# A change to a kernel

A Trainium2 kernel in Tile for eight cores. Each change is traced through the code before it is run; then its result is given, and at the end why.

## The inputs

From the reference program:

~~~python
D_MODEL = 1024
BATCH = 1
SEQ = 512
DEPTH = 2
N_MIXERS = 2
N_A_LAYERS = (DEPTH + 1) // 2
N_B_LAYERS = DEPTH // 2
CONV_KERNEL = 31
POOL_WINDOWS = (2, 4, 8, 16)
N_POOL_GROUPS = len(POOL_WINDOWS)
POOL_GROUP_DIM = D_MODEL // N_POOL_GROUPS
D_FF = ((8 * D_MODEL // 3 + 127) // 128) * 128
FFN_CONV_KERNEL = 3
RMS_EPS = 1e-6
LN_EPS = 1e-5
kernel_name = "hybrid_conformerconv_msnpool_convffn"
_drawn_inputs = setup_float32
def setup_float32(seed: int = 0) -> dict:
    key = jax.random.key(0)
    ks = jax.random.split(key, 24)
    f32 = jnp.float32
    D, G, Cg = D_MODEL, N_POOL_GROUPS, POOL_GROUP_DIM
    nrm = lambda k, shape, sc: jax.random.normal(k, shape, f32) * sc
    gain = lambda k, shape: 1.0 + 0.05 * jax.random.normal(k, shape, f32)
    return {
        "x": jax.random.normal(ks[0], (BATCH, SEQ, D), f32),
        "norm_mix": gain(ks[1], (DEPTH, D)),
        "norm_ffn": gain(ks[2], (DEPTH, D)),
        "conv_w_pw1": nrm(ks[3], (N_A_LAYERS, D, 2 * D), D ** -0.5),
        "conv_b_pw1": nrm(ks[4], (N_A_LAYERS, 2 * D), 0.02),
        "conv_w_dw": nrm(ks[5], (N_A_LAYERS, CONV_KERNEL, D), CONV_KERNEL ** -0.5),
        "conv_b_dw": nrm(ks[6], (N_A_LAYERS, D), 0.02),
        "conv_ln_g": gain(ks[7], (N_A_LAYERS, D)),
        "conv_ln_b": nrm(ks[8], (N_A_LAYERS, D), 0.02),
        "conv_w_pw2": nrm(ks[9], (N_A_LAYERS, D, D), D ** -0.5),
        "conv_b_pw2": nrm(ks[10], (N_A_LAYERS, D), 0.02),
        "pool_w": nrm(ks[11], (N_B_LAYERS, G, Cg, Cg), Cg ** -0.5),
        "pool_b": nrm(ks[12], (N_B_LAYERS, D), 0.02),
        "pool_scale": gain(ks[13], (N_B_LAYERS, D)),
        "ffn_w_up": nrm(ks[14], (DEPTH, D, 2 * D_FF), D ** -0.5),
        "ffn_w_dw": nrm(ks[15], (DEPTH, FFN_CONV_KERNEL, D_FF), FFN_CONV_KERNEL ** -0.5),
        "ffn_b_dw": nrm(ks[16], (DEPTH, D_FF), 0.02),
        "ffn_w_down": nrm(ks[17], (DEPTH, D_FF, D), D_FF ** -0.5),
        "final_norm": gain(ks[18], (D,)),
    }
def setup_float32(seed=0):
    import zlib
    import numpy as np
    out = dict(_drawn_inputs(seed))
    spreads = {}
    factors = {'conv_b_pw1': 4.253,
     'conv_ln_b': 5.035,
     'conv_b_pw2': 3.193,
     'pool_b': 4.289,
     'ffn_b_dw': 4.644}
    for name, (base, spread) in spreads.items():
        noise = np.random.default_rng([zlib.crc32(name.encode()), seed]).standard_normal(out[name].shape)
        drawn = base * np.exp(spread * noise) if base else spread * noise
        out[name] = __import__('jax').numpy.asarray(drawn.astype(out[name].dtype))
    for name, factor in factors.items():
        out[name] = (out[name] * factor).astype(out[name].dtype)
    return out
def setup_inputs():
    return {k: jnp.asarray(v).astype(jnp.bfloat16) for k, v in setup_float32(0).items()}
~~~

## The kernel

This version passes the check below.

~~~python
from concourse import mybir
import concourse.bass as bass
BF = mybir.dt.bfloat16
F32 = mybir.dt.float32
I32 = mybir.dt.int32
ALU = mybir.AluOpType
ACT = mybir.ActivationFunctionType
NCH = 2
D = 1024
S = 512
P = 128
KT = 8
FFC = 352
MT = [(0, 128), (128, 128), (256, 96)]
TW = S // NCH
TS = TW // 8
HALO = 16
RMS_EPS = 1e-6
LN_EPS = 1e-5
WINS = (2, 4, 8, 16)
ALL = ("core_a", "core_b", "hbm")
def input_shard_spec():
    return {
        "conv_w_dw": (None, None, ALL),
        "conv_b_dw": (None, ALL),
        "ffn_w_dw": (None, None, ALL),
        "ffn_b_dw": (None, ALL),
        "ffn_w_down": (None, ALL, None),
    }
def kernel(tc, ins, outs):
    nc = tc.nc
    out = outs[0]
    x = ins["x"]
    pid = nc.partition_id()
    with (
        tc.sbuf_pool(name="w", bufs=1) as wp,
        tc.sbuf_pool(name="a", bufs=1) as ap_,
        tc.sbuf_pool(name="t", bufs=2) as tp,
        tc.psum_pool(name="pu", bufs=4) as pu,
        tc.psum_pool(name="pd", bufs=2) as pd,
        tc.psum_pool(name="pt", bufs=2) as pt,
    ):
        xo = wp.tile([NCH * TS, D], BF, name="xo")
        for c in range(NCH):
            nc.sync.dma_start(out=xo[c * TS:(c + 1) * TS, :], in_=x[0, bass.ds(pid * TS + c * TW, TS), :])
        pa = wp.tile([P, P], BF, name="pa")
        nc.vector.memset(pa[:], 0.0)
        nc.scalar.dma_start(out=pa[0:16, :], in_=ins["norm_mix"].rearrange("l (k p) -> (l k) p", p=P))
        nc.scalar.dma_start(out=pa[16:47, :], in_=ins["conv_w_dw"][0])
        nc.gpsimd.dma_start(out=pa[47:48, :], in_=ins["conv_b_dw"][0:1, :])
        nc.gpsimd.dma_start(out=pa[48:49, :], in_=ins["conv_b_pw1"][0:1, bass.ds(pid * P, P)])
        nc.gpsimd.dma_start(out=pa[49:50, :], in_=ins["conv_b_pw1"][0:1, bass.ds(pid * P + D, P)])
        w1 = wp.tile([P, KT, 2, P], BF, name="w1")
        for h in range(2):
            nc.sync.dma_start(
                out=w1[:, :, h, :],
                in_=ins["conv_w_pw1"][0, :, bass.ds(pid * P + h * D, P)].rearrange("(k p) e -> p k e", p=P))
        pb = wp.tile([P, P], BF, name="pb")
        nc.vector.memset(pb[:], 0.0)
        r8 = lambda n: ins[n].rearrange("l (k p) -> (l k) p", p=P)
        for i, n in enumerate(["conv_ln_g", "conv_ln_b", "conv_b_pw2", "pool_b", "pool_scale"]):
            nc.scalar.dma_start(out=pb[8 * i:8 * i + 8, :], in_=r8(n))
        nc.scalar.dma_start(out=pb[40:56, :], in_=r8("norm_ffn"))
        nc.scalar.dma_start(out=pb[56:64, :], in_=ins["final_norm"].rearrange("(k p) -> k p", p=P))
        fw = ins["ffn_w_dw"]
        fb = ins["ffn_b_dw"]
        for m, (m0, mw) in enumerate(MT):
            nc.scalar.dma_start(out=pb[64 + 8 * m:70 + 8 * m, 0:mw], in_=fw[:, :, m0:m0 + mw].rearrange("l t f -> (l t) f"))
            nc.scalar.dma_start(out=pb[70 + 8 * m:72 + 8 * m, 0:mw], in_=fb[:, m0:m0 + mw])
        w2 = wp.tile([P, KT, D], BF, name="w2")
        nc.sync.dma_start(out=w2[:], in_=ins["conv_w_pw2"][0].rearrange("(k p) e -> p k e", p=P))
        wup, wdn = [], []
        for l in range(2):
            wu = wp.tile([P, KT, 2, FFC], BF, name=f"wup{l}")
            wd = wp.tile([P, 3, D], BF, name=f"wdn{l}")
            wup.append(wu)
            wdn.append(wd)
        def load_ffn(l):
            for h in range(2):
                nc.sync.dma_start(
                    out=wup[l][:, :, h, :],
                    in_=ins["ffn_w_up"][l, :, bass.ds(pid * FFC + h * 2816, FFC)].rearrange("(k p) f -> p k f", p=P))
            for m, (m0, mw) in enumerate(MT):
                nc.sync.dma_start(out=wdn[l][0:mw, m, :], in_=ins["ffn_w_down"][l, m0:m0 + mw, :])
        load_ffn(0)
        pw = wp.tile([P, 4, 2, 256], BF, name="pw")
        nc.sync.dma_start(out=pw[:], in_=ins["pool_w"][0].rearrange("g (k p) e -> p g k e", p=P))
        load_ffn(1)
        ident = wp.tile([P, P], BF, name="ident")
        nc.gpsimd.memset(ident[:], 1.0)
        nc.gpsimd.affine_select(out=ident[:], in_=ident[:], compare_op=ALU.is_equal, fill=0.0, base=0,
                                pattern=[[-1, P]], channel_multiplier=1)
        ones = wp.tile([P, P], BF, name="ones")
        nc.vector.memset(ones[:], 1.0 / D)
        ict = wp.tile([P, 4, 2 * TS], F32, name="ict")
        for g, w in enumerate(WINS):
            nc.vector.memset(ict[:, g, :], 1.0 / w)
            for t in range(w - 1):
                nc.vector.memset(ict[:, g, t:t + 1], 1.0 / (t + 1))
        def params(src, name):
            ps = pt.tile([P, P], BF, name="pst")
            nc.tensor.transpose(ps[:], src[:], ident[:])
            o = wp.tile([P, P], F32, name=name)
            nc.vector.tensor_copy(o[:], ps[:])
            return o
        prA = params(pa, "prA")
        gmix = [prA[:, 0:8], prA[:, 8:16]]
        wdw = prA[:, 16:47]
        bdw = prA[:, 47:48]
        b1h = wp.tile([P, 2], F32, name="b1h")
        nc.vector.tensor_scalar(b1h[:], prA[:, 48:50], 0.5, None, ALU.mult)
        def bc(col, w):
            return col.unsqueeze(2).to_broadcast([P, KT, w])
        def bk(row, w, k=KT):
            return row.unsqueeze(1).to_broadcast([P, k, w])
        def meansq(sq, w):
            ps = pt.tile([P, w], F32, name="pst")
            for k in range(KT):
                nc.tensor.matmul(ps[:], ones[:], sq[:, k, :], start=(k == 0), stop=(k == KT - 1))
            return ps
        def rnorm(xt, gcol, w, odt, name):
            sq = tp.tile([P, KT, w], BF, name="sq")
            nc.scalar.activation(sq[:], xt, ACT.Square)
            ps = meansq(sq, w)
            xg = tp.tile([P, KT, w], F32, name="xg")
            nc.vector.tensor_tensor(xg[:], xt, bc(gcol, w), ALU.mult)
            r = rsqrt(ps, RMS_EPS, w)
            h = tp.tile([P, KT, w], odt, name=name)
            nc.vector.tensor_tensor(h[:], xg[:], bk(r[:], w), ALU.mult)
            return h
        def rsqrt(ps, eps, w):
            v = tp.tile([P, w], F32, name="rv")
            nc.vector.tensor_scalar(v[:], ps[:], eps, None, ALU.add)
            y = tp.tile([P, w], F32, name="ry")
            yi = y[:].bitcast(I32)
            nc.vector.tensor_scalar(yi, v[:].bitcast(I32), 1, None, ALU.logical_shift_right)
            nc.vector.tensor_scalar(yi, yi, -1.0, float(0x5F3759DF), ALU.mult, ALU.add)
            a = tp.tile([P, w], F32, name="ra")
            for _ in range(2):
                nc.vector.tensor_tensor(a[:], y[:], y[:], ALU.mult)
                nc.vector.scalar_tensor_tensor(a[:], a[:], -0.5, v[:], ALU.mult, ALU.mult)
                nc.vector.scalar_tensor_tensor(y[:], a[:], 1.5, y[:], ALU.add, ALU.mult)
            return y
        H0 = [ap_.tile([P, 8, KT, TS], BF, name=f"H0_{c}") for c in range(NCH)]
        U = [ap_.tile([P, 8, TS], BF, name=f"U_{c}") for c in range(NCH)]
        H1 = [[ap_.tile([P, 8, KT, TS], BF, name=f"H1_{l}_{c}") for c in range(NCH)] for l in range(2)]
        NPC = 2
        MPP = KT // NPC
        WD = [TS + HALO, TS]
        RCV = [[[ap_.tile([P, 8, MPP, WD[l]], BF, name=f"rcv{l}_{c}_{q}") for q in range(NPC)]
                for c in range(NCH)] for l in range(2)]
        Y = [ap_.tile([P, 8, 256], BF, name=f"Y_{c}") for c in range(NCH)]
        allb = [t[:] for t in H0 + U + H1[0] + H1[1] + Y] + [t[:] for l in RCV for c in l for t in c]
        nsem = NCH * (1 + 1 + 2 + 2 * NPC + 1)
        with tc.collective(replica_groups=[list(range(8))], shared_outs=allb, sems=nsem) as cc:
            sems = list(cc.sems)
            def send(dst, src, **kw):
                s = sems.pop()
                inc = cc.remote_dma_broadcast_einops(dst, src, remote_sem=s, **kw)
                cc.wait_inc(s, inc, acquire=[dst])
            AG = "R p (k t) -> S p R (k t)"
            def allgather(dst, h):
                send(dst[:].rearrange("p r k t -> p r (k t)"), h[:].rearrange("p k t -> p (k t)"),
                     repeat="R p f -> S p R f")
            xT = ap_.tile([P, KT, NCH * TS], F32, name="xT")
            ps = pt.tile([P, KT, NCH * TS], BF, name="pst")
            for k in range(KT):
                nc.tensor.transpose(ps[:, k, :], xo[:, k * P:(k + 1) * P], ident[0:NCH * TS, 0:NCH * TS])
            nc.vector.tensor_copy(xT[:], ps[:])
            for c in range(NCH):
                h = rnorm(xT[:, :, c * TS:(c + 1) * TS], gmix[0], TS, BF, "h")
                allgather(H0[c], h)
            prB = params(pb, "prB")
            lng, lnb, b2, plb, pls = [prB[:, 8 * i:8 * i + 8] for i in range(5)]
            gffn = [prB[:, 40:48], prB[:, 48:56]]
            gfin = prB[:, 56:64]
            fdw = [[[prB[:, 64 + 8 * m + 3 * l + t:65 + 8 * m + 3 * l + t] for t in range(3)] for m in range(3)] for l in range(2)]
            fdb = [[prB[:, 70 + 8 * m + l:71 + 8 * m + l] for m in range(3)] for l in range(2)]
            diag = wp.tile([P, 31, P], BF, name="diag")
            for k in range(31):
                nc.vector.tensor_scalar(diag[:, k, :], ident[:], wdw[:, k:k + 1], None, ALU.mult)
            sb = wp.tile([P, KT], F32, name="sb")
            nc.vector.tensor_tensor(sb[:], plb, pls, ALU.mult)
            xb = ap_.tile([P, KT, NCH * TS], F32, name="xb")
            nc.vector.tensor_tensor(xb[:], xT[:], bc(b2, NCH * TS), ALU.add)
            ub = ap_.tile([P, 30 + S], BF, name="ub")
            nc.vector.memset(ub[:, 0:30], 0.0)
            def conv_a(c):
                pa_ = pu.tile([P, TW], F32, name="up")
                pg = pu.tile([P, TW], F32, name="up")
                for h, pp in enumerate((pa_, pg)):
                    for k in range(KT):
                        nc.tensor.matmul(pp[:], w1[:, k, h, :], H0[c][:, :, k, :], start=(k == 0), stop=(k == KT - 1))
                ah = tp.tile([P, TW], F32, name="ah")
                nc.scalar.activation(ah[:], pa_[:], ACT.Identity, bias=b1h[:, 0:1], scale=0.5)
                th = tp.tile([P, TW], F32, name="th")
                nc.scalar.activation(th[:], pg[:], ACT.Tanh, bias=b1h[:, 1:2], scale=0.5)
                nc.vector.scalar_tensor_tensor(ub[:, 30 + c * TW:30 + (c + 1) * TW], th[:], 1.0, ah[:], ALU.add, ALU.mult)
                pc = pd.tile([P, TW], F32, name="dn")
                for k in range(31):
                    nc.tensor.matmul(pc[:], diag[:, k, :], ub[:, c * TW + k:c * TW + k + TW], start=(k == 0), stop=(k == 30))
                v = tp.tile([P, TW], BF, name="v")
                nc.scalar.activation(v[:], pc[:], ACT.Identity, bias=bdw)
                send(U[c][:], v[:].rearrange("p (s t) -> p s t", s=8), rearrange="R p S t -> S p R t")
            x1 = [ap_.tile([P, KT, TS + HALO], F32, name=f"x1_{c}") for c in range(NCH)]
            def conv_b(c):
                u = U[c]
                mean = meansq(u, TS)
                dl = tp.tile([P, KT, TS], F32, name="dl")
                nc.vector.tensor_tensor(dl[:], u[:], bk(mean[:], TS), ALU.subtract)
                sq = tp.tile([P, KT, TS], BF, name="sq")
                nc.scalar.activation(sq[:], dl[:], ACT.Square)
                ps = meansq(sq, TS)
                nc.vector.tensor_tensor(dl[:], dl[:], bc(lng, TS), ALU.mult)
                r = rsqrt(ps, LN_EPS, TS)
                nc.vector.tensor_tensor(dl[:], dl[:], bk(r[:], TS), ALU.mult)
                nc.vector.tensor_tensor(dl[:], dl[:], bc(lnb, TS), ALU.add)
                vv = tp.tile([P, KT, TS], BF, name="vv")
                nc.scalar.activation(vv[:], dl[:], ACT.Silu)
                po = pt.tile([P, KT, TS], F32, name="pst")
                for m in range(KT):
                    for k in range(KT):
                        nc.tensor.matmul(po[:, m, :], w2[:, k, m * P:(m + 1) * P], vv[:, k, :], start=(k == 0), stop=(k == KT - 1))
                nc.vector.memset(x1[c][:, :, 0:HALO], 0.0)
                nc.vector.tensor_tensor(x1[c][:, :, HALO:], po[:], xb[:, :, c * TS:(c + 1) * TS], ALU.add)
                h = rnorm(x1[c][:, :, HALO:], gffn[0], TS, BF, "h")
                allgather(H1[0][c], h)
            acts = [ap_.tile([P, 3, 2 + S], BF, name=f"act{l}") for l in range(2)]
            for l in range(2):
                nc.vector.memset(acts[l][:, :, 0:2], 0.0)
            snds = {}
            def ffn(l, c, xres):
                H = H1[l][c]
                act = acts[l]
                hid = tp.tile([P, 3, TW], BF, name="hid")
                o = 2 + c * TW
                for m, (m0, mw) in enumerate(MT):
                    pA = pu.tile([P, TW], F32, name="up")
                    pG = pu.tile([P, TW], F32, name="up")
                    for h, pp in enumerate((pA, pG)):
                        for k in range(KT):
                            nc.tensor.matmul(pp[0:mw, :], wup[l][:, k, h, m0:m0 + mw], H[:, :, k, :],
                                             start=(k == 0), stop=(k == KT - 1))
                    nc.scalar.activation(act[0:mw, m, o:o + TW], pA[0:mw, :], ACT.Identity)
                    t0 = tp.tile([P, TW], F32, name="t0")
                    nc.vector.tensor_scalar(t0[0:mw, :], act[0:mw, m, o:o + TW], fdw[l][m][2][0:mw], fdb[l][m][0:mw], ALU.mult, ALU.add)
                    nc.vector.scalar_tensor_tensor(t0[0:mw, :], act[0:mw, m, o - 1:o - 1 + TW], fdw[l][m][1][0:mw], t0[0:mw, :], ALU.mult, ALU.add)
                    nc.vector.scalar_tensor_tensor(t0[0:mw, :], act[0:mw, m, o - 2:o - 2 + TW], fdw[l][m][0][0:mw], t0[0:mw, :], ALU.mult, ALU.add)
                    sg = tp.tile([P, TW], F32, name="sg")
                    nc.scalar.activation(sg[0:mw, :], t0[0:mw, :], ACT.Silu)
                    nc.vector.tensor_tensor(hid[0:mw, m, :], pG[0:mw, :], sg[0:mw, :], ALU.mult)
                W = WD[l]
                hl = W - TS
                snd = tp.tile([P, 9, KT, W], BF, name=f"snd{l}")
                snds[l, c] = snd
                if hl:
                    if c == 0:
                        nc.vector.memset(snd[:, 0, :, 0:hl], 0.0)
                    else:
                        nc.vector.tensor_copy(snd[:, 0, :, 0:hl], snds[l, c - 1][:, 8, :, 0:hl])
                mp = 512 // TW
                for q in range(NPC):
                    for mm in range(q * MPP, (q + 1) * MPP, mp):
                        pq = pd.tile([P, mp, TW], F32, name="dn")
                        for j in range(mp):
                            for k, (m0, mw) in enumerate(MT):
                                nc.tensor.matmul(pq[:, j, :], wdn[l][0:mw, k, (mm + j) * P:(mm + j + 1) * P], hid[0:mw, k, :],
                                                 start=(k == 0), stop=(k == 2))
                        src = pq[:].rearrange("p m (s t) -> p s m t", s=8)
                        nc.scalar.copy(snd[:, 0:8, mm:mm + mp, hl:], src)
                        if hl:
                            nc.vector.tensor_copy(snd[:, 1:9, mm:mm + mp, 0:hl], src[:, :, :, TS - hl:])
                    if hl:
                        tgt = snd[:, bass.ds(pid + 1, 1), q * MPP:(q + 1) * MPP, 0:hl].squeeze(1)
                        nc.vector.tensor_tensor(tgt, tgt, xres[:, q * MPP:(q + 1) * MPP, TS:TS + hl], ALU.add)
                    send(RCV[l][c][q][:], snd[:, 0:8, q * MPP:(q + 1) * MPP, :], rearrange="R p S m w -> S p R m w")
            def reduce(l, c, xres, name):
                W = WD[l]
                xo_ = tp.tile([P, KT, W], F32, name=name)
                for q in range(NPC):
                    ps = pt.tile([P, MPP, W], F32, name="pst")
                    for r in range(8):
                        nc.tensor.matmul(ps[:], ident[:], RCV[l][c][q][:, r, :, :], start=(r == 0), stop=(r == 7))
                    nc.vector.tensor_tensor(xo_[:, q * MPP:(q + 1) * MPP, :], ps[:], xres[:, q * MPP:(q + 1) * MPP, :], ALU.add)
                return xo_
            x3 = [ap_.tile([P, KT, TS], F32, name=f"x3_{c}") for c in range(NCH)]
            ic = ap_.tile([P, 4, TS], F32, name="ic")
            nc.vector.tensor_scalar(ic[:], ict[:, :, bass.ds((pid + 7) // 8 * TS, TS)], 1.0, None, ALU.mult)
            def pool_mix(c):
                W = TS + HALO
                x2 = reduce(0, c, x1[c][:], "x2")
                h = rnorm(x2[:], gmix[1], W, F32, "hp")
                xs = tp.tile([P, KT, TS], F32, name="xs")
                nc.vector.tensor_tensor(xs[:], x2[:, :, HALO:], bc(sb[:], TS), ALU.add)
                Sm = tp.tile([P, KT, TS], F32, name="Sm")
                cur = h
                for i, sh in enumerate((1, 2, 4, 8)):
                    k0 = 2 * i
                    nc.vector.tensor_tensor(Sm[:, k0:k0 + 2, :], cur[:, k0:k0 + 2, HALO:], cur[:, k0:k0 + 2, HALO - sh:W - sh], ALU.add)
                    if i < 3:
                        nx = tp.tile([P, KT, W], F32, name=f"win{i}")
                        lo = 2 * sh - 1
                        nc.vector.tensor_tensor(nx[:, k0 + 2:, lo:], cur[:, k0 + 2:, lo:], cur[:, k0 + 2:, lo - sh:W - sh], ALU.add)
                        cur = nx
                pin = tp.tile([P, KT, TS], BF, name="pin")
                if c == 0:
                    for g in range(4):
                        nc.vector.tensor_tensor(Sm[:, 2 * g:2 * g + 2, :], Sm[:, 2 * g:2 * g + 2, :], bk(ic[:, g, :], TS, 2), ALU.mult)
                    nc.vector.tensor_tensor(pin[:], Sm[:], h[:, :, HALO:], ALU.subtract)
                else:
                    for g, w in enumerate(WINS):
                        nc.vector.scalar_tensor_tensor(pin[:, 2 * g:2 * g + 2, :], Sm[:, 2 * g:2 * g + 2, :], 1.0 / w,
                                                       h[:, 2 * g:2 * g + 2, HALO:], ALU.mult, ALU.subtract)
                po = pt.tile([P, KT, TS], F32, name="pst")
                for m in range(KT):
                    for k in range(2):
                        nc.tensor.matmul(po[:, m, :], pw[:, m // 2, k, (m % 2) * P:(m % 2 + 1) * P], pin[:, m // 2 * 2 + k, :],
                                         start=(k == 0), stop=(k == 1))
                nc.vector.tensor_tensor(x3[c][:], po[:], bc(pls, TS), ALU.mult)
                nc.vector.tensor_tensor(x3[c][:], x3[c][:], xs[:], ALU.add)
                hh = rnorm(x3[c][:], gffn[1], TS, BF, "h")
                allgather(H1[1][c], hh)
            def final(c):
                x4 = reduce(1, c, x3[c][:], "x4")
                y = rnorm(x4[:], gfin, TS, BF, "h")
                ps = pt.tile([P, 2, P], BF, name="pst")
                for k in range(KT):
                    q = k // 2
                    nc.tensor.transpose(ps[q * TS:(q + 1) * TS, k % 2, :], y[:, k, :], ident[:])
                yt = tp.tile([P, 256], BF, name="yt")
                nc.vector.tensor_copy(yt[:], ps[:].rearrange("t k p -> t (k p)"))
                send(Y[c][:], yt[:], repeat="R t d -> S t R d")
                for q in range(4):
                    nc.sync.dma_start(
                        out=out[0, c * TW:(c + 1) * TW, q * 256:(q + 1) * 256].rearrange("(r t) d -> t r d", r=8),
                        in_=Y[c][q * TS:(q + 1) * TS, :, :])
            for c in range(NCH):
                conv_a(c)
            for c in range(NCH):
                conv_b(c)
            ffn(0, 0, x1[0])
            for c in range(1, NCH):
                pool_mix(c - 1)
                ffn(0, c, x1[c])
            ffn(1, 0, None)
            pool_mix(NCH - 1)
            for c in range(1, NCH):
                final(c - 1)
                ffn(1, c, None)
            final(NCH - 1)
~~~

## The check

Each version is built for the chip and then run in the instruction-level simulator with its race detector on. The run must end, and the outputs must be finite and agree with the reference within bounds. A version can fail by a data race, a semaphore race, a deadlock, NaN or inf, wrong values, a read of memory that it has not written, or a refusal by the build. The simulator fills memory that was never written with NaN and refuses most reads of bytes that still belong to an earlier tile. Tile gives a tile its slot at its first write; tiles of one tag take their slots in the order in which the code first writes them, while other ready work may be reordered; a deadlock over slots is found when the kernel is built.

## Change 1, to the kernel above

~~~diff
--- before.py
+++ after.py
@@ -1,5 +1,7 @@
 from concourse import mybir
 import concourse.bass as bass
+import ml_dtypes
+import numpy as np
 BF = mybir.dt.bfloat16
 F32 = mybir.dt.float32
 I32 = mybir.dt.int32
@@ -43,49 +45,61 @@
         xo = wp.tile([NCH * TS, D], BF, name="xo")
         for c in range(NCH):
             nc.sync.dma_start(out=xo[c * TS:(c + 1) * TS, :], in_=x[0, bass.ds(pid * TS + c * TW, TS), :])
-        pa = wp.tile([P, P], BF, name="pa")
-        nc.vector.memset(pa[:], 0.0)
-        nc.scalar.dma_start(out=pa[0:16, :], in_=ins["norm_mix"].rearrange("l (k p) -> (l k) p", p=P))
-        nc.scalar.dma_start(out=pa[16:47, :], in_=ins["conv_w_dw"][0])
-        nc.gpsimd.dma_start(out=pa[47:48, :], in_=ins["conv_b_dw"][0:1, :])
-        nc.gpsimd.dma_start(out=pa[48:49, :], in_=ins["conv_b_pw1"][0:1, bass.ds(pid * P, P)])
-        nc.gpsimd.dma_start(out=pa[49:50, :], in_=ins["conv_b_pw1"][0:1, bass.ds(pid * P + D, P)])
+        SYNC = mybir.DependencyInfo(mybir.DependencyClass.Sync, mybir.DependencyReason.DATA)
+        def after(later, earlier, why):
+            tc.add_manual_dep(later.ins, earlier.ins.name, SYNC, reason=why)
         w1 = wp.tile([P, KT, 2, P], BF, name="w1")
         for h in range(2):
             nc.sync.dma_start(
                 out=w1[:, :, h, :],
                 in_=ins["conv_w_pw1"][0, :, bass.ds(pid * P + h * D, P)].rearrange("(k p) e -> p k e", p=P))
+        pa = wp.tile([P, P], BF, name="pa")
+        nc.vector.memset(pa[:], 0.0)
+        nc.scalar.dma_start(out=pa[0:16, :], in_=ins["norm_mix"].rearrange("l (k p) -> (l k) p", p=P))
+        nc.scalar.dma_start(out=pa[16:47, :], in_=ins["conv_w_dw"][0])
+        nc.scalar.dma_start(out=pa[47:48, :], in_=ins["conv_b_dw"][0:1, :])
+        nc.sync.dma_start(out=pa[48:50, :], in_=ins["conv_b_pw1"][0].rearrange("(h e) -> h e", h=2)[:, bass.ds(pid * P, P)])
         pb = wp.tile([P, P], BF, name="pb")
         nc.vector.memset(pb[:], 0.0)
         r8 = lambda n: ins[n].rearrange("l (k p) -> (l k) p", p=P)
         for i, n in enumerate(["conv_ln_g", "conv_ln_b", "conv_b_pw2", "pool_b", "pool_scale"]):
             nc.scalar.dma_start(out=pb[8 * i:8 * i + 8, :], in_=r8(n))
         nc.scalar.dma_start(out=pb[40:56, :], in_=r8("norm_ffn"))
-        nc.scalar.dma_start(out=pb[56:64, :], in_=ins["final_norm"].rearrange("(k p) -> k p", p=P))
         fw = ins["ffn_w_dw"]
         fb = ins["ffn_b_dw"]
         for m, (m0, mw) in enumerate(MT):
             nc.scalar.dma_start(out=pb[64 + 8 * m:70 + 8 * m, 0:mw], in_=fw[:, :, m0:m0 + mw].rearrange("l t f -> (l t) f"))
             nc.scalar.dma_start(out=pb[70 + 8 * m:72 + 8 * m, 0:mw], in_=fb[:, m0:m0 + mw])
         w2 = wp.tile([P, KT, D], BF, name="w2")
-        nc.sync.dma_start(out=w2[:], in_=ins["conv_w_pw2"][0].rearrange("(k p) e -> p k e", p=P))
-        wup, wdn = [], []
-        for l in range(2):
-            wu = wp.tile([P, KT, 2, FFC], BF, name=f"wup{l}")
-            wd = wp.tile([P, 3, D], BF, name=f"wdn{l}")
-            wup.append(wu)
-            wdn.append(wd)
-        def load_ffn(l):
-            for h in range(2):
-                nc.sync.dma_start(
-                    out=wup[l][:, :, h, :],
-                    in_=ins["ffn_w_up"][l, :, bass.ds(pid * FFC + h * 2816, FFC)].rearrange("(k p) f -> p k f", p=P))
-            for m, (m0, mw) in enumerate(MT):
-                nc.sync.dma_start(out=wdn[l][0:mw, m, :], in_=ins["ffn_w_down"][l, m0:m0 + mw, :])
-        load_ffn(0)
+        wup = [wp.tile([P, KT, 2, FFC], BF, name=f"wup{l}") for l in range(2)]
+        wdn = [wp.tile([P, 3, D], BF, name=f"wdn{l}") for l in range(2)]
         pw = wp.tile([P, 4, 2, 256], BF, name="pw")
-        nc.sync.dma_start(out=pw[:], in_=ins["pool_w"][0].rearrange("g (k p) e -> p g k e", p=P))
-        load_ffn(1)
+        plsb = wp.tile([P, D], BF, name="plsb")
+        gfb = wp.tile([P, 256], BF, name="gfb")
+        queue = []
+        def big(out_, in_, *gates):
+            d = nc.sync.dma_start(out=out_, in_=in_)
+            if len(queue) >= 2:
+                after(d, queue[-2], "two weight loads in flight")
+            for g in gates:
+                after(d, g, "exchange first")
+            queue.append(d)
+        def load_w2(*gates):
+            for i in range(4):
+                big(w2[:, 2 * i:2 * i + 2, :], ins["conv_w_pw2"][0, 256 * i:256 * (i + 1), :].rearrange("(k p) e -> p k e", p=P), *gates)
+        def load_up(l, *gates):
+            for i in range(2):
+                for h in range(2):
+                    big(wup[l][:, 4 * i:4 * i + 4, h, :],
+                        ins["ffn_w_up"][l, 512 * i:512 * (i + 1), bass.ds(pid * FFC + h * 2816, FFC)].rearrange("(k p) f -> p k f", p=P), *gates)
+        def load_dn(l):
+            big(wdn[l][:, 0:2, :], ins["ffn_w_down"][l, 0:256, :].rearrange("(k p) e -> p k e", p=P))
+            big(wdn[l][0:96, 2, :], ins["ffn_w_down"][l, 256:352, :])
+        def load_pool():
+            big(pw[:], ins["pool_w"][0].rearrange("g (k p) e -> p g k e", p=P))
+            big(plsb[:], ins["pool_scale"][0:1, :].partition_broadcast(P))
+            for q in range(4):
+                big(gfb[q * TS:(q + 1) * TS, :], ins["final_norm"][q * 256:(q + 1) * 256].unsqueeze(0).partition_broadcast(TS))
         ident = wp.tile([P, P], BF, name="ident")
         nc.gpsimd.memset(ident[:], 1.0)
         nc.gpsimd.affine_select(out=ident[:], in_=ident[:], compare_op=ALU.is_equal, fill=0.0, base=0,
@@ -103,6 +117,35 @@
             o = wp.tile([P, P], F32, name=name)
             nc.vector.tensor_copy(o[:], ps[:])
             return o
+        eps = {}
+        for e in (RMS_EPS, LN_EPS):
+            hi = float(np.float32(e).astype(ml_dtypes.bfloat16))
+            t = wp.tile([2, P], BF, name=f"eps{len(eps)}")
+            nc.gpsimd.memset(t[:], e - hi)
+            nc.gpsimd.memset(t[0:1, :], hi)
+            eps[e] = t
+        one2 = wp.tile([2, 64], BF, name="one2")
+        nc.gpsimd.memset(one2[:], 1.0)
+        NT = NCH * TS
+        xsq = wp.tile([NT, D], BF, name="xsq")
+        ss = wp.tile([NT, 1], F32, name="ss")
+        nc.scalar.activation(xsq[:], xo[:], ACT.Square, scale=1.0 / 32, accum_out=ss[:])
+        rs = wp.tile([NT, 1], F32, name="rs")
+        na = wp.tile([NT, 1], F32, name="na")
+        nc.vector.tensor_scalar(ss[:], ss[:], RMS_EPS, None, ALU.add)
+        nc.vector.tensor_scalar(rs[:].bitcast(I32), ss[:].bitcast(I32), -0.5, float(0x5F3759DF), ALU.mult, ALU.add)
+        for _ in range(2):
+            nc.vector.tensor_tensor(na[:], rs[:], rs[:], ALU.mult)
+            nc.vector.scalar_tensor_tensor(na[:], na[:], -0.5, ss[:], ALU.mult, ALU.mult)
+            nc.vector.scalar_tensor_tensor(rs[:], na[:], 1.5, rs[:], ALU.add, ALU.mult)
+        hx = wp.tile([NT, D], BF, name="hx")
+        nc.vector.tensor_scalar(hx[:], xo[:], rs[:], None, ALU.mult)
+        xps = pt.tile([P, KT, NT], BF, name="pst")
+        for k in range(KT):
+            nc.tensor.transpose(xps[:, k, :], hx[:, k * P:(k + 1) * P], ident[0:NT, 0:NT])
+        hxT = [wp.tile([P, KT, TS], BF, name=f"hxT{c}") for c in range(NCH)]
+        for c in range(NCH):
+            nc.vector.tensor_copy(hxT[c][:], xps[:, :, c * TS:(c + 1) * TS])
         prA = params(pa, "prA")
         gmix = [prA[:, 0:8], prA[:, 8:16]]
         wdw = prA[:, 16:47]
@@ -113,69 +156,77 @@
             return col.unsqueeze(2).to_broadcast([P, KT, w])
         def bk(row, w, k=KT):
             return row.unsqueeze(1).to_broadcast([P, k, w])
-        def meansq(sq, w):
+        def meansq(sq, w, e=None):
             ps = pt.tile([P, w], F32, name="pst")
+            if e:
+                nc.tensor.matmul(ps[:], eps[e][:], one2[:, 0:w], start=True, stop=False)
             for k in range(KT):
-                nc.tensor.matmul(ps[:], ones[:], sq[:, k, :], start=(k == 0), stop=(k == KT - 1))
+                nc.tensor.matmul(ps[:], ones[:], sq[:, k, :], start=(k == 0 and not e), stop=(k == KT - 1))
             return ps
-        def rnorm(xt, gcol, w, odt, name):
-            sq = tp.tile([P, KT, w], BF, name="sq")
-            nc.scalar.activation(sq[:], xt, ACT.Square)
-            ps = meansq(sq, w)
-            xg = tp.tile([P, KT, w], F32, name="xg")
-            nc.vector.tensor_tensor(xg[:], xt, bc(gcol, w), ALU.mult)
-            r = rsqrt(ps, RMS_EPS, w)
-            h = tp.tile([P, KT, w], odt, name=name)
-            nc.vector.tensor_tensor(h[:], xg[:], bk(r[:], w), ALU.mult)
-            return h
-        def rsqrt(ps, eps, w):
-            v = tp.tile([P, w], F32, name="rv")
-            nc.vector.tensor_scalar(v[:], ps[:], eps, None, ALU.add)
+        def rsqrt(ps, w):
             y = tp.tile([P, w], F32, name="ry")
-            yi = y[:].bitcast(I32)
-            nc.vector.tensor_scalar(yi, v[:].bitcast(I32), 1, None, ALU.logical_shift_right)
-            nc.vector.tensor_scalar(yi, yi, -1.0, float(0x5F3759DF), ALU.mult, ALU.add)
+            nc.vector.tensor_scalar(y[:].bitcast(I32), ps[:].bitcast(I32), -0.5, float(0x5F3759DF), ALU.mult, ALU.add)
             a = tp.tile([P, w], F32, name="ra")
             for _ in range(2):
                 nc.vector.tensor_tensor(a[:], y[:], y[:], ALU.mult)
-                nc.vector.scalar_tensor_tensor(a[:], a[:], -0.5, v[:], ALU.mult, ALU.mult)
+                nc.vector.scalar_tensor_tensor(a[:], a[:], -0.5, ps[:], ALU.mult, ALU.mult)
                 nc.vector.scalar_tensor_tensor(y[:], a[:], 1.5, y[:], ALU.add, ALU.mult)
             return y
+        def rnorm(xt, w, odt, name):
+            sq = tp.tile([P, KT, w], BF, name="sq")
+            nc.scalar.activation(sq[:], xt, ACT.Square)
+            r = rsqrt(meansq(sq, w, RMS_EPS), w)
+            h = tp.tile([P, KT, w], odt, name=name)
+            nc.vector.tensor_tensor(h[:], xt, bk(r[:], w), ALU.mult)
+            return h
         H0 = [ap_.tile([P, 8, KT, TS], BF, name=f"H0_{c}") for c in range(NCH)]
         U = [ap_.tile([P, 8, TS], BF, name=f"U_{c}") for c in range(NCH)]
         H1 = [[ap_.tile([P, 8, KT, TS], BF, name=f"H1_{l}_{c}") for c in range(NCH)] for l in range(2)]
         NPC = 2
         MPP = KT // NPC
         WD = [TS + HALO, TS]
-        RCV = [[[ap_.tile([P, 8, MPP, WD[l]], BF, name=f"rcv{l}_{c}_{q}") for q in range(NPC)]
+        RCV = [[[ap_.tile([P, 8, MPP, TS], BF, name=f"rcv{l}_{c}_{q}") for q in range(NPC)]
                 for c in range(NCH)] for l in range(2)]
+        RCH = [[ap_.tile([P, 8, MPP, HALO], BF, name=f"rch{c}_{q}") for q in range(NPC)] for c in range(NCH)]
+        XH = [ap_.tile([P, 9, KT, HALO], BF, name=f"xh_{c}") for c in range(NCH)]
         Y = [ap_.tile([P, 8, 256], BF, name=f"Y_{c}") for c in range(NCH)]
-        allb = [t[:] for t in H0 + U + H1[0] + H1[1] + Y] + [t[:] for l in RCV for c in l for t in c]
-        nsem = NCH * (1 + 1 + 2 + 2 * NPC + 1)
+        allb = [t[:] for t in H0 + U + XH + H1[0] + H1[1] + Y] + [t[:] for l in RCV for c in l for t in c] + [t[:] for c in RCH for t in c]
+        nsem = NCH * (1 + 1 + 1 + 2 + 3 * NPC + 1)
         with tc.collective(replica_groups=[list(range(8))], shared_outs=allb, sems=nsem) as cc:
             sems = list(cc.sems)
             def send(dst, src, **kw):
                 s = sems.pop()
                 inc = cc.remote_dma_broadcast_einops(dst, src, remote_sem=s, **kw)
                 cc.wait_inc(s, inc, acquire=[dst])
-            AG = "R p (k t) -> S p R (k t)"
+                return cc.last_trigger
             def allgather(dst, h):
-                send(dst[:].rearrange("p r k t -> p r (k t)"), h[:].rearrange("p k t -> p (k t)"),
+                return send(dst[:].rearrange("p r k t -> p r (k t)"), h[:].rearrange("p k t -> p (k t)"),
                      repeat="R p f -> S p R f")
-            xT = ap_.tile([P, KT, NCH * TS], F32, name="xT")
-            ps = pt.tile([P, KT, NCH * TS], BF, name="pst")
+            gates = [allgather(H0[c], hxT[c]) for c in range(NCH)]
+            load_w2(gates[-1])
+            load_up(0)
+            load_dn(0)
+            load_pool()
             for k in range(KT):
-                nc.tensor.transpose(ps[:, k, :], xo[:, k * P:(k + 1) * P], ident[0:NCH * TS, 0:NCH * TS])
+                nc.vector.tensor_scalar(w1[:, k, :, :], w1[:, k, :, :], gmix[0][:, k:k + 1], None, ALU.mult)
+            xT = ap_.tile([P, KT, NT], F32, name="xT")
+            ps = pt.tile([P, KT, NT], BF, name="pst")
+            for k in range(KT):
+                nc.tensor.transpose(ps[:, k, :], xo[:, k * P:(k + 1) * P], ident[0:NT, 0:NT])
             nc.vector.tensor_copy(xT[:], ps[:])
-            for c in range(NCH):
-                h = rnorm(xT[:, :, c * TS:(c + 1) * TS], gmix[0], TS, BF, "h")
-                allgather(H0[c], h)
             prB = params(pb, "prB")
             lng, lnb, b2, plb, pls = [prB[:, 8 * i:8 * i + 8] for i in range(5)]
             gffn = [prB[:, 40:48], prB[:, 48:56]]
-            gfin = prB[:, 56:64]
             fdw = [[[prB[:, 64 + 8 * m + 3 * l + t:65 + 8 * m + 3 * l + t] for t in range(3)] for m in range(3)] for l in range(2)]
             fdb = [[prB[:, 70 + 8 * m + l:71 + 8 * m + l] for m in range(3)] for l in range(2)]
+            def fold_up(l):
+                for k in range(KT):
+                    nc.vector.tensor_scalar(wup[l][:, k, :, :], wup[l][:, k, :, :], gffn[l][:, k:k + 1], None, ALU.mult)
+            def fold_pool():
+                for g in range(4):
+                    for k in range(2):
+                        nc.vector.scalar_tensor_tensor(pw[:, g, k, :], pw[:, g, k, :], gmix[1][:, 2 * g + k:2 * g + k + 1],
+                                                       plsb[:, g * 256:(g + 1) * 256], ALU.mult, ALU.mult)
             diag = wp.tile([P, 31, P], BF, name="diag")
             for k in range(31):
                 nc.vector.tensor_scalar(diag[:, k, :], ident[:], wdw[:, k:k + 1], None, ALU.mult)
@@ -210,9 +261,9 @@
                 nc.vector.tensor_tensor(dl[:], u[:], bk(mean[:], TS), ALU.subtract)
                 sq = tp.tile([P, KT, TS], BF, name="sq")
                 nc.scalar.activation(sq[:], dl[:], ACT.Square)
-                ps = meansq(sq, TS)
+                ps = meansq(sq, TS, LN_EPS)
                 nc.vector.tensor_tensor(dl[:], dl[:], bc(lng, TS), ALU.mult)
-                r = rsqrt(ps, LN_EPS, TS)
+                r = rsqrt(ps, TS)
                 nc.vector.tensor_tensor(dl[:], dl[:], bk(r[:], TS), ALU.mult)
                 nc.vector.tensor_tensor(dl[:], dl[:], bc(lnb, TS), ALU.add)
                 vv = tp.tile([P, KT, TS], BF, name="vv")
@@ -221,15 +272,25 @@
                 for m in range(KT):
                     for k in range(KT):
                         nc.tensor.matmul(po[:, m, :], w2[:, k, m * P:(m + 1) * P], vv[:, k, :], start=(k == 0), stop=(k == KT - 1))
-                nc.vector.memset(x1[c][:, :, 0:HALO], 0.0)
                 nc.vector.tensor_tensor(x1[c][:, :, HALO:], po[:], xb[:, :, c * TS:(c + 1) * TS], ALU.add)
-                h = rnorm(x1[c][:, :, HALO:], gffn[0], TS, BF, "h")
-                allgather(H1[0][c], h)
+                xl = tp.tile([P, KT, HALO], BF, name="xl")
+                nc.gpsimd.tensor_copy(xl[:], x1[c][:, :, TS:])
+                return xl, rnorm(x1[c][:, :, HALO:], TS, BF, "h0")
+            def conv_s(c, xl, h):
+                t = allgather(H1[0][c], h)
+                send(XH[c][:, 1:9, :, :].rearrange("p r k t -> p r (k t)"), xl[:].rearrange("p k t -> p (k t)"),
+                     repeat="R p f -> S p R f")
+                if c == 0:
+                    nc.gpsimd.memset(XH[c][:, 0, :, :], 0.0)
+                else:
+                    nc.gpsimd.tensor_copy(XH[c][:, 0, :, :], XH[c - 1][:, 8, :, :])
+                nc.gpsimd.tensor_copy(x1[c][:, :, 0:HALO], XH[c][:, bass.ds(pid, 1), :, :].squeeze(1))
+                return t
             acts = [ap_.tile([P, 3, 2 + S], BF, name=f"act{l}") for l in range(2)]
             for l in range(2):
                 nc.vector.memset(acts[l][:, :, 0:2], 0.0)
             snds = {}
-            def ffn(l, c, xres):
+            def ffn(l, c):
                 H = H1[l][c]
                 act = acts[l]
                 hid = tp.tile([P, 3, TW], BF, name="hid")
@@ -243,44 +304,44 @@
                                              start=(k == 0), stop=(k == KT - 1))
                     nc.scalar.activation(act[0:mw, m, o:o + TW], pA[0:mw, :], ACT.Identity)
                     t0 = tp.tile([P, TW], F32, name="t0")
-                    nc.vector.tensor_scalar(t0[0:mw, :], act[0:mw, m, o:o + TW], fdw[l][m][2][0:mw], fdb[l][m][0:mw], ALU.mult, ALU.add)
+                    nc.scalar.activation(t0[0:mw, :], pA[0:mw, :], ACT.Identity, bias=fdb[l][m][0:mw], scale=fdw[l][m][2][0:mw])
                     nc.vector.scalar_tensor_tensor(t0[0:mw, :], act[0:mw, m, o - 1:o - 1 + TW], fdw[l][m][1][0:mw], t0[0:mw, :], ALU.mult, ALU.add)
                     nc.vector.scalar_tensor_tensor(t0[0:mw, :], act[0:mw, m, o - 2:o - 2 + TW], fdw[l][m][0][0:mw], t0[0:mw, :], ALU.mult, ALU.add)
                     sg = tp.tile([P, TW], F32, name="sg")
                     nc.scalar.activation(sg[0:mw, :], t0[0:mw, :], ACT.Silu)
                     nc.vector.tensor_tensor(hid[0:mw, m, :], pG[0:mw, :], sg[0:mw, :], ALU.mult)
-                W = WD[l]
-                hl = W - TS
-                snd = tp.tile([P, 9, KT, W], BF, name=f"snd{l}")
+                hl = WD[l] - TS
+                snd = ap_.tile([P, 9, KT, TS], BF, name=f"snd{l}_{c}")
                 snds[l, c] = snd
-                if hl:
-                    if c == 0:
-                        nc.vector.memset(snd[:, 0, :, 0:hl], 0.0)
-                    else:
-                        nc.vector.tensor_copy(snd[:, 0, :, 0:hl], snds[l, c - 1][:, 8, :, 0:hl])
+                if hl and c == 0:
+                    nc.gpsimd.memset(snd[:, 0, :, :], 0.0)
+                elif hl:
+                    nc.gpsimd.tensor_copy(snd[:, 0, :, TS - hl:], snds[l, c - 1][:, 8, :, TS - hl:])
                 mp = 512 // TW
                 for q in range(NPC):
+                    ms = slice(q * MPP, (q + 1) * MPP)
                     for mm in range(q * MPP, (q + 1) * MPP, mp):
                         pq = pd.tile([P, mp, TW], F32, name="dn")
                         for j in range(mp):
                             for k, (m0, mw) in enumerate(MT):
                                 nc.tensor.matmul(pq[:, j, :], wdn[l][0:mw, k, (mm + j) * P:(mm + j + 1) * P], hid[0:mw, k, :],
                                                  start=(k == 0), stop=(k == 2))
-                        src = pq[:].rearrange("p m (s t) -> p s m t", s=8)
-                        nc.scalar.copy(snd[:, 0:8, mm:mm + mp, hl:], src)
-                        if hl:
-                            nc.vector.tensor_copy(snd[:, 1:9, mm:mm + mp, 0:hl], src[:, :, :, TS - hl:])
+                        nc.scalar.copy(snd[:, 1:9, mm:mm + mp, :], pq[:].rearrange("p m (s t) -> p s m t", s=8))
+                    send(RCV[l][c][q][:], snd[:, 1:9, ms, :], rearrange="R p S m w -> S p R m w")
                     if hl:
-                        tgt = snd[:, bass.ds(pid + 1, 1), q * MPP:(q + 1) * MPP, 0:hl].squeeze(1)
-                        nc.vector.tensor_tensor(tgt, tgt, xres[:, q * MPP:(q + 1) * MPP, TS:TS + hl], ALU.add)
-                    send(RCV[l][c][q][:], snd[:, 0:8, q * MPP:(q + 1) * MPP, :], rearrange="R p S m w -> S p R m w")
+                        sh = tp.tile([P, 8, MPP, hl], BF, name="sh")
+                        nc.gpsimd.tensor_copy(sh[:], snd[:, 0:8, ms, TS - hl:])
+                        send(RCH[c][q][:], sh[:], rearrange="R p S m w -> S p R m w")
             def reduce(l, c, xres, name):
                 W = WD[l]
                 xo_ = tp.tile([P, KT, W], F32, name=name)
                 for q in range(NPC):
                     ps = pt.tile([P, MPP, W], F32, name="pst")
                     for r in range(8):
-                        nc.tensor.matmul(ps[:], ident[:], RCV[l][c][q][:, r, :, :], start=(r == 0), stop=(r == 7))
+                        nc.tensor.matmul(ps[:, :, W - TS:], ident[:], RCV[l][c][q][:, r, :, :], start=(r == 0), stop=(r == 7))
+                    if W > TS:
+                        for r in range(8):
+                            nc.tensor.matmul(ps[:, :, 0:W - TS], ident[:], RCH[c][q][:, r, :, :], start=(r == 0), stop=(r == 7))
                     nc.vector.tensor_tensor(xo_[:, q * MPP:(q + 1) * MPP, :], ps[:], xres[:, q * MPP:(q + 1) * MPP, :], ALU.add)
                 return xo_
             x3 = [ap_.tile([P, KT, TS], F32, name=f"x3_{c}") for c in range(NCH)]
@@ -289,9 +350,9 @@
             def pool_mix(c):
                 W = TS + HALO
                 x2 = reduce(0, c, x1[c][:], "x2")
-                h = rnorm(x2[:], gmix[1], W, F32, "hp")
+                h = rnorm(x2[:], W, F32, "hp")
                 xs = tp.tile([P, KT, TS], F32, name="xs")
-                nc.vector.tensor_tensor(xs[:], x2[:, :, HALO:], bc(sb[:], TS), ALU.add)
+                nc.gpsimd.tensor_tensor(xs[:], x2[:, :, HALO:], bc(sb[:], TS), ALU.add)
                 Sm = tp.tile([P, KT, TS], F32, name="Sm")
                 cur = h
                 for i, sh in enumerate((1, 2, 4, 8)):
@@ -316,35 +377,40 @@
                     for k in range(2):
                         nc.tensor.matmul(po[:, m, :], pw[:, m // 2, k, (m % 2) * P:(m % 2 + 1) * P], pin[:, m // 2 * 2 + k, :],
                                          start=(k == 0), stop=(k == 1))
-                nc.vector.tensor_tensor(x3[c][:], po[:], bc(pls, TS), ALU.mult)
-                nc.vector.tensor_tensor(x3[c][:], x3[c][:], xs[:], ALU.add)
-                hh = rnorm(x3[c][:], gffn[1], TS, BF, "h")
-                allgather(H1[1][c], hh)
+                nc.vector.tensor_tensor(x3[c][:], po[:], xs[:], ALU.add)
+                return rnorm(x3[c][:], TS, BF, "h1")
             def final(c):
                 x4 = reduce(1, c, x3[c][:], "x4")
-                y = rnorm(x4[:], gfin, TS, BF, "h")
+                y = rnorm(x4[:], TS, BF, "h2")
                 ps = pt.tile([P, 2, P], BF, name="pst")
                 for k in range(KT):
                     q = k // 2
                     nc.tensor.transpose(ps[q * TS:(q + 1) * TS, k % 2, :], y[:, k, :], ident[:])
                 yt = tp.tile([P, 256], BF, name="yt")
-                nc.vector.tensor_copy(yt[:], ps[:].rearrange("t k p -> t (k p)"))
+                nc.vector.tensor_tensor(yt[:], ps[:].rearrange("t k p -> t (k p)"), gfb[:], ALU.mult)
                 send(Y[c][:], yt[:], repeat="R t d -> S t R d")
                 for q in range(4):
                     nc.sync.dma_start(
                         out=out[0, c * TW:(c + 1) * TW, q * 256:(q + 1) * 256].rearrange("(r t) d -> t r d", r=8),
                         in_=Y[c][q * TS:(q + 1) * TS, :, :])
-            for c in range(NCH):
-                conv_a(c)
-            for c in range(NCH):
-                conv_b(c)
-            ffn(0, 0, x1[0])
-            for c in range(1, NCH):
-                pool_mix(c - 1)
-                ffn(0, c, x1[c])
-            ffn(1, 0, None)
-            pool_mix(NCH - 1)
-            for c in range(1, NCH):
-                final(c - 1)
-                ffn(1, c, None)
-            final(NCH - 1)
+            conv_a(0)
+            cb0 = conv_b(0)
+            conv_a(1)
+            fold_up(0)
+            conv_s(0, *cb0)
+            cb1 = conv_b(1)
+            g = conv_s(1, *cb1)
+            load_up(1, g)
+            load_dn(1)
+            fold_pool()
+            ffn(0, 0)
+            h0 = pool_mix(0)
+            ffn(0, 1)
+            allgather(H1[1][0], h0)
+            fold_up(1)
+            h1 = pool_mix(1)
+            allgather(H1[1][1], h1)
+            ffn(1, 0)
+            final(0)
+            ffn(1, 1)
+            final(1)
~~~

### Trace

1. The diff in order:
 - Imports; `SYNC` and `after` add manual dependencies.
 - `pa` loads move behind `w1`; two bias rows become one `pa[48:50]` DMA; `pb[56:64]` loses `final_norm`.
 - Weight loads pass through `big`, gated; new `plsb` and `gfb`.
 - New `eps`, `one2`, `xsq`, `ss`, `rs`, `na`, `hx`, `hxT`; the first norm runs row-wise.
 - `meansq` takes an epsilon matmul; `rsqrt` reads PSUM; `rnorm` drops the gain; `rv` and `xg` go.
 - `RCV` narrows; `RCH` and `XH` are new; `nsem` changes.
 - Gains fold into `w1`, `wup`, `pw`.
 - `conv_s` is new; `snd` moves from `tp` to `ap_`, four tiles; `sh`, `xl`, `h0`, `h1`, `h2` are new tags.
 - `reduce` runs two groups per tile; the tail order changes.

2. `pa[48:50]`. `rearrange("(h e) -> h e", h=2)[:, bass.ds(pid * P, P)]` gives rows starting at pid*128 and 1024+pid*128. These are the old two rows. `pb[56:64]` stays at its memset zero, and no `gfin` reads it.

3. First norm. Does `scale=1.0 / 32` match the mean? (x/32)² summed over 1024 is the mean square. `accum_out=ss[:]` is F32. `hx` lacks the gain, and `w1[:, k, :, :]` is multiplied by `gmix[0][:, k:k+1]` before `conv_a` reads it. The contraction channel is k*128+p in both, so it agrees.

4. Epsilon. `t` is [2, 128]: row 0 holds hi, row 1 e-hi. The matmul against `one2[:, 0:w]`, K=2, w at most 48 of 64 columns, gives e. It carries `start=True`; the k=0 matmul then has `start=False`. One group, eight more matmuls, stop at k=7.

5. `rsqrt(ps, w)`. Each instruction has one PSUM tensor: `tensor_scalar` reads `ps` alone, `scalar_tensor_tensor` reads `a` from SBUF and `ps`. The Trainium skill allows one PSUM tensor input on VectorE. The seed changes from a shift to -0.5 times the integer; the half-bit difference disappears under two Newton passes.

6. Semaphores. Sends: H0 2, U 2, H1 4, XH 2, RCV 2·2·2 = 8, RCH 2·2 = 4, Y 2, in all 24. `nsem` = 2·(1+1+1+2+6+1) = 24. Every `sems.pop()` gets its own semaphore.

7. Halo. Core pid needs the tail of core pid-1. `XH[c][:, 1:9]` holds core r in slot r+1, and the read takes slot pid. Pid 0, c=0: slot 0, zeroed. Pid 0, c=1: slot 0, copied from `XH[0][:, 8]`, core 7's tail. Pid 3: slot 3, core 2. For the FFN part, `sh` sends slots 0 to 7, so core S gets block S-1. Slot 0 for c=1 comes from `snds[l, 0][:, 8]`. The residual halo is now added once, locally, through `x1`. The local writes touch slot 0 only and the remote ones slots 1 to 8, so the two cannot overlap.

8. `reduce`, l=0. `ps` is [128, 4, 48] F32, 768 bytes, one bank. Group one fills columns 16 to 47, then group two starts on columns 0 to 15. The skill's PSUM page says `first_mm` clears bits and not data over the bank; group one is already complete, so its sums survive.

9. `fold_pool`: row channel (2g+k)*128+p takes `gmix[1]`, and column channel g*256+e takes `plsb`. Then x3 = po + x2 + plb·pls, as before. The window sum is per channel, so the gain commutes. `gfb[q*32:(q+1)*32]` holds channels q*256 onward, matching `yt` row q*32+t, columns (k%2)*128+p.

10. Order. Could `fold_up(0)` stall VectorE in a cycle? `load_up(0)` waits on earlier loads and on `gates[-1]`, the trigger of a gather whose source `hxT` comes earlier on VectorE. No cycle. `load_up(1, g)` waits on the second `conv_s`, whose producers precede it. PSUM keeps 4+2+2 slots. What `cc.last_trigger` yields is not in the printed lines.

11. Space: is growth small? New persistent tiles say otherwise, so bytes per partition follow. Pool `w`: xo 2048, w1 4096, pa and pb 512, w2 16384, wup 22528, wdn 12288, pw 4096, plsb 2048, gfb 512, ident and ones 512, ict 1024, eps 512, one2 128, xsq 2048, ss, rs and na 12, hx 2048, hxT 1024, prA and prB 1024, b1h 8, diag 7936, sb 32. Sum 80820.

12. Pool `a`: H0 8192, U 1024, H1 16384, RCV 8·2048 = 16384, RCH 4096, XH 2·2304 = 4608, Y 8192, xT and xb 4096, ub 1084, x1 3072, acts 6168, snd 4·4608 = 18432, x3 2048, ic 512. Sum 94292.

13. Pool `t`, per slot: sq 768, ry and ra 384, ah and th 2048, v 512, dl 1024, vv 512, xl 256, h0 512, hid 1536, t0 and sg 2048, sh 1024, x2 and hp 3072, xs and Sm 2048, win0 to win2 4608, pin 512, h1 512, x4 1024, h2 512, yt 512. Sum 23424, two slots each: 46848.

14. Total 80820 + 94292 + 46848 = 221960 bytes, 216.8 KiB. The skill's SBUF page gives 224 KiB per partition less a 16 KiB descriptor scratch, about 208 KiB or 212992 bytes. Does the old kernel fit the same count? Its `w` is 72488, its `a` 71252, and its `t` has snd0 6912, snd1 4608, xg 1536, rv 192 and one `h`, 34368 per slot, 68736 in two. Total 212476, below 212992 by 516. The count therefore agrees with the passing code, and the new version stands 8968 bytes over. The saving in `tp`, 21888, is smaller than the growth of 8332 in `w` plus 23040 in `a`.

15. Could tiles share? Every `wp` and `ap_` tile has its own name, and each tag has one slot; no two of the counted names coincide. The remaining doubt is whether the scratch is held back when no plain DMA is issued from GpSimd any more; the printed lines do not decide that.

16. Weighing. The data flow, semaphore count, halos and PSUM groups close. The byte total exceeds the documented room on every schedule, and this would be met before any run, as a refusal for space. Should the builder's room be larger, the version would be expected to pass, with the slot-0 write into `XH` as its riskiest access, closed by the disjoint slots 1 to 8. The forecast is a build refusal, held with moderate confidence.

Verdict before the run: the build refuses it (chance of passing: 42 in 100).

### Result

The version was refused by the build.

~~~text
ValueError: Not enough space for pool "t" with 45.75 kb per partition, max_allocated=0 in MemoryType.SB. There was 36.6875 kb per partition left
Pool allocated at kernel.py:47
~~~

## Trying a fix

Steps 11 to 14 already found this fault. The message's 45.75 kb is step 13's 46848 bytes for pool "t"; its 36.6875 kb, 37568 bytes, is what "w" and "a" leave. The repair must free at least 9280 bytes: sharing `snd` across layers gives 9216, and letting `hx` take `xsq`'s slot gives 2048.

~~~diff
--- before.py
+++ after.py
@@ -139,5 +139,5 @@
             nc.vector.scalar_tensor_tensor(na[:], na[:], -0.5, ss[:], ALU.mult, ALU.mult)
             nc.vector.scalar_tensor_tensor(rs[:], na[:], 1.5, rs[:], ALU.add, ALU.mult)
-        hx = wp.tile([NT, D], BF, name="hx")
+        hx = wp.tile([NT, D], BF, name="xsq")
         nc.vector.tensor_scalar(hx[:], xo[:], rs[:], None, ALU.mult)
         xps = pt.tile([P, KT, NT], BF, name="pst")
@@ -312,5 +312,5 @@
                     nc.vector.tensor_tensor(hid[0:mw, m, :], pG[0:mw, :], sg[0:mw, :], ALU.mult)
                 hl = WD[l] - TS
-                snd = ap_.tile([P, 9, KT, TS], BF, name=f"snd{l}_{c}")
+                snd = ap_.tile([P, 9, KT, TS], BF, name=f"snd_{c}")
                 snds[l, c] = snd
                 if hl and c == 0:
~~~

The two names free 11264 bytes, so 48832 stand against 46848, with 1984 to spare. The new risk is slot reuse. `ffn(1, c)` now waits for the sends of `ffn(0, c)` and for the read of slot 8 by `ffn(0, 1)`, all earlier in the code, so no cycle arises. Nothing reads `xsq`. What remains is a fault that the refusal hid, in the gated loads, the exchanges or the rounding of the folded gains. Chance of passing: 77 in 100.

The patched version passed the check.

The run confirms that the build finds room and that the results agree; the patched version was not run on a chip. The patch cures the fault for the check by lowering the need. It gives up separate `snd` tiles per layer, so `ffn(1, c)` waits for the layer 0 uses. Neither rename was run alone. One name for `win0` to `win2` would be another place, saving 6144 bytes over two slots; alone that falls short of 9280.

## Why change 1 failed

All SBUF pools open together share the bytes of one partition, and here a pool takes its slot count times the sum of its tags, padding apart. The rule comes from the size in the message and the printed shapes. Before the change the three pools came to 212476 bytes by the count of the printed shapes, which protected these lines by a narrow margin. By the same count the change adds 8332 to `w` and 23040 to `a`, and takes only 21888 from `t`.

On a chip. The build refuses this version, so no program exists and nothing reaches a chip.

The trace in hindsight. The forecast was right. Steps 11 to 14 decided it, and their sum for pool `t` stands.

Step 14 is false in "8968 bytes over": the message gives 46848 less 37568, which is 9280. The room was taken as 212992, while 175112 counted plus 37568 left is 212680; the printed lines do not itemise the 312 between. That difference mattered to the repair: sharing `snd` alone gives 9216, enough for the trace's figure and 64 short of the message's.

Step 5 is too wide in "Each instruction has one PSUM tensor": the `tensor_tensor` and the last `scalar_tensor_tensor` of each pass read SBUF alone. The limit of one PSUM input still holds.

Step 15 left open whether the descriptor scratch is still held back. The room found lies close to the 208 KiB of the Trainium skill's SBUF page, so it was not given to the pools. The unprinted `cc.last_trigger` of step 10 played no part in the refusal, and the patched version passed with it in place.

To carry over. When a change adds tiles, gives them more names or moves them between pools, add up all the pools in bytes, first for the passing kernel to learn how little room is left, then for the new one.
